# A change to a kernel

A Trainium2 kernel in raw Bass. Each change is traced through the code before it is run; then its result is given, and at the end why.

## The inputs

From the reference program:

~~~python
D_MODEL = 1024
BATCH = 1
SEQ = 1024
DEPTH = 1
N_META = 16
GRID_W = 64
BRANCH_W = D_MODEL // 2
D_MIX = 3 * BRANCH_W
NORM_EPS = 1e-6
NA_HD = 64
NA_HEADS = BRANCH_W // NA_HD
WIN_R = 8
WIN_C = 16
GLA_HEADS = 4
GLA_DV = BRANCH_W // GLA_HEADS
GLA_DK = GLA_DV // 2
GLA_KW = GLA_HEADS * GLA_DK
GLA_LR = 16
GLA_NORMALIZER = 16.0
GLA_CHUNK = 64
GLA_NORM_EPS = 1e-5
RW_N = 64
RW_HEADS = BRANCH_W // RW_N
RW_W_LORA = 64
RW_A_LORA = 64
RW_V_LORA = 32
RW_GN_EPS = 64e-5
CONV_W = 3
NA_COLS = 4 * BRANCH_W
GLA_COLS = 2 * GLA_KW + 2 * BRANCH_W + 2 * GLA_LR
RW_SHIFT_COLS = 3 * BRANCH_W + 2 * RW_W_LORA + 2 * RW_A_LORA
RW_COLS = RW_SHIFT_COLS + BRANCH_W
P_IN = NA_COLS + GLA_COLS + RW_COLS
_first_inputs = first_inputs
_narrow_inputs = first_inputs
DEPTH_2 = 2
N_MIXERS = 2
HEAD_DIM = 64
N_Q_HEADS = D_MODEL // HEAD_DIM
N_KV_HEADS = N_Q_HEADS // 4
GQA_GROUP = N_Q_HEADS // N_KV_HEADS
WINDOW = 128
BLOCK = 128
ROT_DIM = HEAD_DIM // 4
ROPE_THETA = 500000.0
def setup_inputs(seed=0):
    out = dict(first_inputs(seed))
    for name, value in second_inputs(seed + 1).items():
        if name != "x":
            out[name + "_2"] = value
    return out
def setup_inputs(seed=0):
    import zlib
    import numpy as np
    out = dict(_drawn_inputs(seed))
    spreads = {}
    factors = {'attn_sink_2': 64.0, 'lru_b_rgate_2': 55.421, 'lru_b_igate_2': 33.595}
    for name, (base, spread) in spreads.items():
        noise = np.random.default_rng([zlib.crc32(name.encode()), seed]).standard_normal(out[name].shape)
        drawn = base * np.exp(spread * noise) if base else spread * noise
        out[name] = __import__('jax').numpy.asarray(drawn.astype(out[name].dtype))
    for name, factor in factors.items():
        out[name] = (out[name] * factor).astype(out[name].dtype)
    return out
~~~

## The kernel

This version passes the check below. Parts that the changes do not touch are left out, as marked.

~~~python
from contextlib import ExitStack, contextmanager
import numpy as np
import concourse.bass as bass
from concourse import mybir
F32 = mybir.dt.float32
I32 = mybir.dt.int32
U32 = mybir.dt.uint32
ALU = mybir.AluOpType
ACT = mybir.ActivationFunctionType
AX = mybir.AxisListType
P = 128
D = 1024
KD = D // P
SEQ = 1024
META = 16
# ... lines 16 to 18 left out
COLS = X0 + SEQ
NT = SEQ // P
NC = SEQ // CH
# ... lines 22 to 24 left out
BW = 512
# ... lines 26 to 32 left out
RB = 4
# ... lines 34 to 36 left out
NE, FF, CAP = 16, 1024, 128
# ... lines 38 to 42 left out
        self.sem, self.n = sem, 0
    def up(self, by=1):
        self.n += by
        return self.sem, by
    def now(self):
        return self.sem, self.n
class Core:
    def __init__(self, nc, ctx):
        self.nc, self.phases = nc, 0
        self.constants_done = Tally(ctx.enter_context(nc.semaphore("constants_done")))
        self.first_in = [Tally(ctx.enter_context(nc.semaphore(f"first_in{i}"))) for i in range(2)]
# ... lines 54 to 62 left out
    def sb(self, name, shape, dt=F32):
        return self.own(name, shape, dt)
    def sem(self, name):
        t = Tally(self.ctx.enter_context(self.nc.semaphore(f"{name}_{self.number}")))
        self.tallies.append(t)
        return t
# ... lines 69 to 71 left out
        for first in [n for n in numbers if n - 1 not in numbers]:
# ... lines 73 to 82 left out
        st = Stage(k, sb, ctx)
# ... lines 84 to 86 left out
    gp, done = k.nc.gpsimd, k.constants_done
# ... lines 88 to 95 left out
        gp.affine_select(out=ap, in_=ap, compare_op=ALU.is_ge, fill=0.0, base=base, pattern=[[col, cols]],
                         channel_multiplier=part).then_inc(*done.up())
# ... lines 98 to 110 left out
    k.first = [sb(f"first_block{i}", [P, KD, P], F32) for i in range(2)]
# ... lines 112 to 117 left out
        xt, dump, stat = ([st.sb(f"{n}{u}", [P, w]) for u in range(4)]
                          for n, w in (("x_tile", D), ("squares", D), ("norm_stats", 2)))
        x_in = [st.sem(f"x_in{u}") for u in range(4)]
        eps = st.sb("norm_eps", [P, 1])
        g_in, zeroed, eps_set = st.sem("norm_g_in"), st.sem("hnT_zeroed"), st.sem("eps_set")
        squared, logged, rooted = st.sem("squared"), st.sem("logged"), st.sem("rooted")
        scaled, turned, stored = st.sem("scaled"), st.sem("turned"), st.sem("hnT_stored")
        n = NT + 1
        rows = [P] * NT + [META]
        col = [slice(X0 + t * P, X0 + (t + 1) * P) for t in range(NT)] + [slice(M0, X0)]
        src = [io["x"][0, t * P:(t + 1) * P, :] for t in range(NT)] + [io["meta"]]
# ... lines 129 to 137 left out
        def gpsimd(gp):
            gp.wait_ge(*k.constants_done.now())
            gp.memset(hnT[:, :, 0:M0], 0.0).then_inc(*zeroed.up())
# ... lines 141 to 157 left out
        def vector(ve):
            ve.memset(eps[:, :], 1e-6).then_inc(*eps_set.up())
            ve.wait_ge(g_in.sem, 16)
            for k in range(1, n + 2):
                if k <= n:
                    u, r = (k - 1) % 4, rows[k - 1]
                    ve.wait_ge(rooted.sem, k)
                    ve.tensor_scalar(xt[u][0:r, :], xt[u][0:r, :], stat[u][0:r, 1:2], None,
                                     ALU.mult).then_inc(*scaled.up())
                if k >= 2:
                    u, r = (k - 2) % 4, rows[k - 2]
                    ve.wait_ge(turned.sem, k - 1)
                    for half in range(2):
                        part = ps[2 * u + half][:, 0:512].rearrange("p (b t) -> p b t", b=4)[:, :, 0:r]
                        g = gcol[:, 4 * half:4 * half + 4].unsqueeze(2).broadcast_to([P, 4, r])
                        ve.tensor_tensor(hnT[:, 4 * half:4 * half + 4, col[k - 2]], part, g,
                                         ALU.mult).then_inc(*stored.up())
# ... lines 175 to 190 left out
def project(pe, ps, w, src, spans, banks, out_rows=P):
# ... lines 192 to 206 left out
def attention_branch(k, c, ps, io, hnT, mix, sb):
    nc = k.nc
    with stage(k, sb) as st:
        NP, RING, TILES = BW // P, 4, 16
# ... lines 211 to 222 left out
        ahead, low = [t.now() for t in k.first_in], st.sem("gla_low_cleared")
# ... lines 224 to 234 left out
        stat = [st.sb(f"na_stats{u}", [P, 4, 2]) for u in range(3)]
# ... lines 236 to 240 left out
        w_in = [st.sem(f"na_w_in{i}") for i in range(RING)]
        projected, copied, sig, gated = st.sem("projected"), st.sem("copied"), st.sem("gate_sigmoid"), st.sem("gated")
# ... lines 243 to 255 left out
        at = {}
# ... lines 257 to 274 left out
        def bank(i):
            return ps[2 * (i // 2 % 3) + i % 2]
# ... lines 277 to 624 left out
    keep = st.sb("keep", [P, 2, COLS])
    gp.memset(keep[:, :, :], 1.0).then_inc(*done.up())
    gp.wait_ge(*done.now())
    for d, at in ((0, 0), (1, CH - 1)):
# ... lines 629 to 643 left out
def gla_branch(k, c, ps, io, hnT, mix, sb):
    nc = k.nc
    with stage(k, sb) as st:
        PAIRS, GROUPS = 2, NC // RB
        w3, base = w_blocks(io["w_in"][0]), NA_COLS
        wb = [k.first[1]] + [st.sb(f"w_block{i}", [P, KD, P]) for i in range(1, 3)]
        wv, w_low, ahead = st.sb("w_values", [P, KD, 2 * P]), low_rank(k), k.first_in[0].now()
        gd, up = st.sb("gla_gd", [48, COLS]), st.sb("gla_up", [48, 2 * P])
        upb, ng, eps = st.sb("gla_up_bias", [P, 2, 2]), st.sb("gla_norm", [P, 1]), st.sb("gla_eps", [P, 1])
# ... lines 653 to 658 left out
        S = [st.sb(f"gla_state{d}", [P, NC + 2, P]) for d in range(2)]
# ... lines 660 to 662 left out
        w_in, v_in = [st.sem(f"gla_w_in{i}") for i in range(3)], st.sem("gla_v_in")
        made, emptied = st.sem("made"), [st.sem(f"emptied{b}") for b in range(3)]
        lowered, logged, logsig, summed = (st.sem(n) for n in ("lowered", "logged", "log_sigmoid", "summed"))
# ... lines 666 to 668 left out
        read, o_copied, squared, rooted, sig, gated, scaled, normed = (st.sem(n) for n in (
            "read", "o_copied", "squared", "rooted", "sigmoid", "gated", "scaled", "normed"))
        mix_out = [st.sem(f"mix_out{p}") for p in range(PAIRS)]
        keep = keep_masks(st, nc.gpsimd, g)
# ... lines 673 to 681 left out
        def bank(*name):
            return ps[number[name] % 3]
# ... lines 684 to 745 left out
        def gpsimd(gp):
            gp.wait_ge(*g.now())
            gp.memset(eps[:, :], 1e-5).then_inc(*g.up())
            gp.memset(mask[:, :, :], 1.0).then_inc(*g.up())
            for h in HALF:
                for d, sign in ((0, 1), (1, -1)):
                    gp.wait_ge(*g.now())
                    gp.affine_select(out=mask[h, d, :], in_=mask[h, d, :], compare_op=ALU.is_ge, fill=0.0, base=0,
                                     pattern=[[sign, CH]], channel_multiplier=-sign).then_inc(*g.up())
            for p in range(PAIRS):
                for d in range(2):
                    gp.wait_ge(*g.now())
                    gp.wait_ge(logged.sem, 4 * p + 2 * d + 2)
                    gp.memset(lw[d][:, 0:M0], 0.0).then_inc(*g.up())
# ... lines 760 to 1129 left out
def rwkv_branch(k, c, ps, io, hnT, mix, sb):
    nc = k.nc
    with stage(k, sb) as st:
        PAIRS, GROUPS, FULL = 4, 5, 4
        wb, ahead = k.first + [st.sb("w_block2", [P, KD, P])], [t.now() for t in k.first_in]
# ... lines 1135 to 1144 left out
        S, eps = st.sb("rw_state", [P, 2, CH]), st.sb("rw_eps", [P, 1])
# ... lines 1146 to 1151 left out
        w_in = [st.sem(f"rw_w_in{i}") for i in range(3)]
        projected, copied, mixed_in, ranked, lora, tanhed = (st.sem(n) for n in (
            "projected", "raw_copied", "convolved", "low_rank", "lora", "tanhed"))
        padded, summed, excluded, grown, first_grown, ended, alpha_k, alpha_meta = (st.sem(n) for n in (
            "padded", "summed", "excluded", "grown", "first_grown", "ended", "alpha_k", "alpha_meta"))
        squared, totalled, capped, rooted, keyed, scaled_r, built = (st.sem(n) for n in (
            "squared", "totalled", "capped", "rooted", "keyed", "scaled_r", "kb_ar_built"))
# ... lines 1159 to 1212 left out
        keep = keep_masks(st, nc.gpsimd, g)
# ... lines 1214 to 1270 left out
        def gpsimd(gp):
            for p in range(PAIRS):
                prepare_gpsimd(gp, p)
                for q in range(GROUPS):
                    group_gpsimd(gp, GROUPS * p + q)
# ... lines 1276 to 1618 left out
        def chain_tensor(pe, G, i):
# ... lines 1620 to 1627 left out
            at = (i, L.n - 1 - i)
# ... lines 1629 to 1906 left out
        def convolve(ve, out, blk, raw, copies):
            tap = lambda i: conv[:, i, blk:blk + 1]
            ve.wait_ge(copied.sem, copies)
            ve.tensor_scalar(out[:, s0], raw[:, 1 + M0:1 + COLS], tap(1), None, ALU.mult).then_inc(*mixed_in.up())
            ve.wait_ge(*mixed_in.now())
            ve.scalar_tensor_tensor(out[:, s0], raw[:, M0:COLS], tap(0), out[:, s0], ALU.mult, ALU.add).then_inc(*mixed_in.up())
# ... lines 1913 to 1915 left out
        def sums_vector(ve, p, d):
# ... lines 1917 to 1919 left out
            for ins in chunk_sums(ve, csum, sig_, keep, d):
                ins.then_inc(*summed.up())
# ... lines 1922 to 1951 left out
        def qpd_vector(ve, G):
            L = Lane(G)
            ve.wait_ge(q_made.sem, G + 1)
            for d in range(2):
                ve.tensor_tensor(L.Q[:, d], L.flat(2)[:, d], AR[d][:, L.cols(d), sr], ALU.add).then_inc(*q_ready.up())
# ... lines 1957 to 1968 left out
        def chain_vector(ve, G, i):
# ... lines 1970 to 1974 left out
            at = (i, L.n - 1 - i)
            ve.wait_ge(stepped.sem, FULL * L.F + i + 1)
            ve.wait_ge(ds_ready.sem, 2 * G + 2)
            for d in range(2):
                ve.scalar_tensor_tensor(S[:, d, :], s_bank[:, d, :],
                                        dec[L.p % 2][d][:, L.first[d] + at[d]:L.first[d] + at[d] + 1], L.ds[:, d, at[d], :],
# ... lines 1981 to 2022 left out
        def between_vector(ve, p):
            G, old, new = GROUPS * p - 1, p > 0, p < PAIRS
            if new:
                (excl0, _, excl1, _), raw_z, raw_x, (kx, kk, nrm), tmp = temps(p)
# ... lines 2027 to 2058 left out
            if new:
# ... lines 2060 to 2064 left out
                for j, (col, n) in enumerate(SPANS):
                    ve.wait_ge(totalled.sem, 3 * p + j + 1)
# ... lines 2067 to 2075 left out
            if new:
                convolve(ve, r, p, raw_x, copies_done(p, 1))
                ve.wait_ge(rooted.sem, 2 * p + 2)
# ... lines 2079 to 2105 left out
        def vector(ve):
# ... lines 2107 to 2113 left out
            for p in range(PAIRS):
# ... lines 2115 to 2155 left out
            between_vector(ve, PAIRS)
# ... lines 2157 to 2162 left out
def load_out_project(sp, src, blocks, w, wt, xt, src_in, w_in, taken, beside=lambda t: None):
    wv = w.rearrange("(b p) n -> p b n", p=P)
    def rows(t):
        sp.dma_start(xt[t % 4][:, :, :],
                     src[0:blocks, :, t * P:(t + 1) * P].rearrange("b p t -> p b t")).then_inc(*src_in[t % 4].up(16))
        beside(t)
    rows(0)
    for b in range(0, blocks, 2):
        sp.dma_start(wt[:, b:b + 2, :], wv[:, b:b + 2, :]).then_inc(*w_in[b // 2].up(16))
    for t in range(1, 4):
        rows(t)
    for t in range(4, NT):
        sp.wait_ge(taken.sem, 2 * (t - 3))
        rows(t)
def out_products(pe, ps, blocks, wt, xt, src_in, w_in, used, taken):
    for t in range(NT):
        u = t % 4
        pe.wait_ge(src_in[u].sem, 16 * (t // 4 + 1))
        if t >= 4:
            pe.wait_ge(taken.sem, 2 * (t - 3))
        for b in range(blocks):
            if t == 0 and b % 2 == 0:
                pe.wait_ge(w_in[b // 2].sem, 16)
            for h in range(2):
                m = pe.matmul(ps[2 * u + h][:, :], xt[u][:, b, :], wt[:, b, 512 * h:512 * h + 512], start=b == 0,
                              stop=b == blocks - 1)
        m.then_inc(*used.up())
# ... lines 2190 to 2292 stand in the diff
    turned, even, odd = st.sem("x_turned"), st.sem("x_even_copied"), st.sem("x_odd_copied")
    def part(i):
        return xT[:, 4 * (i % 2):4 * (i % 2) + 4, (i // 2) * P:(i // 2 + 1) * P], \
            ps[i % 8][:, :].rearrange("p (b t) -> p b t", b=4)
    def tensor(pe):
        for i in range(2 * NT):
            t, h = i // 2, i % 2
            if x_in and h == 0:
                pe.wait_ge(*x_in[t].now())
            if i >= 8:
                pe.wait_ge((odd if h else even).sem, i // 2 - 3)
            for b in range(4):
                m = pe.transpose(ps[i % 8][:, b * P:b * P + P], X[:, t, (4 * h + b) * P:(4 * h + b + 1) * P],
                                 c["ident"][:, :])
            m.then_inc(*turned.up())
        pe.wait_ge(even.sem, NT)
        pe.wait_ge(odd.sem, NT)
    def scalar(ac):
        for i in range(0, 2 * NT, 2):
            ac.wait_ge(turned.sem, i + 1)
            ac.activation(*part(i), ACT.Copy).then_inc(*even.up())
    def vector(ve):
        for i in range(1, 2 * NT, 2):
            ve.wait_ge(turned.sem, i + 1)
            ve.tensor_copy(*part(i)).then_inc(*odd.up())
# ... lines 2318 to 2320 left out
def windowed_attention(k, c, ps, io, X, mix, sb):
    nc = k.nc
    with stage(k, sb) as st:
        HQ, HD, PAIRS = 16, 64, 8
        xT = st.sb("xT", [P, KD, SEQ])
        weights = st.sb("a_weights", [P, KD, D])
        flat = weights[:, :, :].rearrange("p k c -> p (k c)")
        wk = flat[:, 0:2048].rearrange("p (k c) -> p k c", k=KD)
        wv = flat[:, 2048:4096].rearrange("p (k c) -> p k c", k=KD)
# ... lines 2330 to 2332 left out
        raw, tmp = (x[:, :, :].rearrange("p k c -> p (k c)") for x in k.first)
        y, ln_g, ln_b = (cos, sin), raw, tmp
        kT, qT = st.sb("ak", [P, 2, SEQ]), st.sb("aq", [P, PAIRS, SEQ])
        vt, oT = st.sb("av", [P, NT, 4 * HD]), xT
        s_sb, pT, stat = ([st.sb(f"a_{n}{u}", shape) for u in range(3)] for n, shape in (
# ... lines 2338 to 2347 left out
        out_made, out_taken, totalled, l_chain, meaned, squared, rooted, shifted, normed, scaled, stored = (st.sem(n) for n in (
            "out_made", "out_taken", "totalled", "ln_chain", "meaned", "squared", "rooted", "shifted", "normed", "scaled", "stored"))
        stored_last = st.sem("stored_last")
        items = [(i % 3, i // PAIRS, i % PAIRS) for i in range(NT * PAIRS)]
# ... lines 2352 to 2374 left out
        def setup_sync(sp):
# ... lines 2376 to 2380 left out
            sp.dma_start(wv, w3[:, :, HQ * HD + 256:HQ * HD + 512]).then_inc(*kv_in[1].up(16))
            wo = io["attn_w_o_2"][0].rearrange("(e h j p) n -> h e p j n", e=2, h=2, p=HD)
            def out_weights(e):
                for h, half in enumerate(HALF):
                    sp.dma_start(weights[half, 4 * e:4 * e + 4, :], wo[h, e]).then_inc(*o_in.up(16))
# ... lines 2386 to 2428 left out
        def turn_tensor(pe, s):
# ... lines 2430 to 2436 left out
            pe.matmul(turn_bank(s)[:, :], rot[:, :], raw[:, side(s)]).then_inc(*turned.up())
        def qkv_tensor(pe):
            for s in range(LATE + 1):
# ... lines 2440 to 2443 left out
                if s == 3:
                    pe.wait_ge(kv_in[1].sem, 16)
                    for t in range(NT):
                        if t >= 2:
                            pe.wait_ge(vtaken.sem, t - 1)
                        for d in range(KD):
                            x = pe.matmul(ps[6 + t % 2][:, 0:256], xT[:, d, t * P:(t + 1) * P], wv[:, d, :], start=d == 0,
                                          stop=d == KD - 1)
                        x.then_inc(*vmade.up())
        def copy_scalar(ac, s):
# ... lines 2454 to 2457 left out
            ac.activation(raw[:, side(s)], main_bank(s)[:, :], ACT.Copy).then_inc(*raw_copied.up())
# ... lines 2459 to 2465 left out
        def cos_vector(ve, s):
            ve.wait_ge(raw_copied.sem, s + 1)
            ve.tensor_tensor(part(ORDER[s]), raw[:, side(s)], cos[:, tokens_of(s)], ALU.mult).then_inc(*cosined.up())
# ... lines 2469 to 2481 left out
        def tensor(pe):
            pe.wait_ge(rotated.sem, LATE)
            pe.wait_ge(vtaken.sem, NT)
            for i in range(STEPS):
                if i in late_turn:
                    turn_tensor(pe, late_turn[i])
                if out_step(i):
# ... lines 2489 to 2492 left out
                    if b0 == 0:
                        pe.wait_ge(o_taken.sem, PAIRS * (t + 1))
                        if t:
                            pe.wait_ge(out_taken.sem, 2 * (t - 1) + half + 1)
                    for b in (b0, b0 + 1):
                        x = pe.matmul(ps[6 + half][:, :], oT[:, b, t * P:(t + 1) * P],
                                      weights[:, b, 512 * half:512 * half + 512], start=b == 0, stop=b == KD - 1)
# ... lines 2500 to 2528 left out
        def scalar(ac):
            ac.preload_act_table_set("natural_log_exp_and_others")
            ac.wait_ge(g.sem, g.n)
            for i in range(STEPS):
# ... lines 2533 to 2538 left out
                if 1 <= i < n + 1:
# ... lines 2540 to 2543 left out
                    for h in range(2):
                        ac.activation(s_sb[u][:, h, 0:w], s_sb[u][:, h, 0:w], ACT.Exp, bias=stat[u][:, 2 + h:3 + h],
                                      accum_out=stat[u][:, 4 + h:5 + h]).then_inc(*exped.up())
# ... lines 2547 to 2553 left out
                if t is not None:
# ... lines 2555 to 2557 left out
                    ac.activation(y[(t + 1) % 2][:, :], y[t % 2][:, :], ACT.Square, bias=lst[:, 3:4],
                                  accum_out=lst[:, 4:5]).then_inc(*squared.up())
                    ac.wait_ge(*squared.now())
                    ac.activation(lst[:, 4:5], lst[:, 4:5], ACT.Ln, bias=lst[:, 7:8], scale=1.0 / D).then_inc(*l_chain.up())
                    ac.wait_ge(*l_chain.now())
                    ac.activation(lst[:, 5:6], lst[:, 4:5], ACT.Exp, scale=-0.5).then_inc(*rooted.up())
# ... lines 2564 to 2568 left out
        def vector(ve):
            ve.wait_ge(g.sem, g.n)
            ve.wait_ge(rotated.sem, LATE)
            for i in range(STEPS):
                if 1 <= i < n + 1:
                    u = items[i - 1][0]
                    ve.wait_ge(exped.sem, 2 * i)
                    ve.reciprocal(stat[u][:, 6:8], stat[u][:, 4:6]).then_inc(*inverted.up())
# ... lines 2577 to 2581 left out
                if i < n:
# ... lines 2583 to 2585 left out
                    for h in range(2):
                        head = 8 * (pair // 4) + 4 * h + pair % 4
                        ve.tensor_tensor_reduce(s_sb[u][:, h, 0:width(qb)], ps[2 * u + h][:, 0:width(qb)],
                                                mask[:, m0:m0 + width(qb)], HD ** -0.5, sink[:, head:head + 1], ALU.add,
                                                ALU.max, stat[u][:, h:h + 1]).then_inc(*chain.up())
# ... lines 2591 to 2596 left out
                if out_step(i) and out_step(i)[2] == 6:
                    t, half, _ = out_step(i)
# ... lines 2599 to 2604 left out
                    ve.scalar_tensor_tensor(y[t % 2][:, s], X[:, t, s], ALPHA, ps[6 + half][:, :], ALU.mult, ALU.add,
                                            accum_out=lst[:, half:half + 1]).then_inc(*out_taken.up())
# ... lines 2607 to 2629 left out
        def gpsimd(gp):
            def set_sink(i):
                u, qb, pair = items[i]
                head = 8 * (pair // 4) + pair % 4
                gp.tensor_copy(s_sb[u][:, :, width(qb):width(qb) + 1],
                               sink[:, head:head + 5:4].unsqueeze(2)).then_inc(*sunk.up())
            gp.wait_ge(small_in.sem, 64)
            gp.wait_ge(g.sem, g.n)
            set_sink(0)
            for i in range(STEPS):
                if i + 1 < n:
                    if i >= 2:
                        gp.wait_ge(p_turned.sem, 2 * (i - 1))
                    set_sink(i + 1)
                t = norm_step(i, 4)
                if t is not None and t < NT - 1:
                    if t == 0:
                        gp.wait_ge(ln_in.sem, 32)
                    gp.wait_ge(scaled.sem, t + 1)
                    gp.tensor_tensor(X[:, t, :], y[t % 2][:, :], ln_b[:, :], ALU.add).then_inc(*stored.up())
# ... lines 2650 to 2659 left out
def lru(k, c, ps, io, X, mix, sb):
    nc = k.nc
    with stage(k, sb) as st:
# ... lines 2663 to 2666 left out
        raw, xc = st.sb("l_raw", [P, 2, SEQ + 3]), st.sb("l_xc", [P, 2, SEQ])
# ... lines 2668 to 2671 left out
        lst, eps = [st.sb(f"ln_stats{i}", [P, 7]) for i in range(2)], st.sb("ln_eps", [P, 1])
# ... lines 2673 to 2678 left out
        w_in, wg_in, wo_in, ln_in = [st.sem(f"l_w_in{i}") for i in range(3)], st.sem("l_wg_in"), st.sem("l_wo_in"), st.sem("ln_in")
        projected, raw_copied, convolved, gated_in, gates = (st.sem(n) for n in (
            "projected", "raw_copied", "convolved", "gates_in", "gates"))
        logged, scaled_in, decayed, tanhed, moved, united, rooted, first, scanned = (st.sem(n) for n in (
# ... lines 2683 to 2685 left out
        out_made, out_taken, totalled, meaned, squared, l_chain, rstd, scaled, stored = (st.sem(n) for n in (
# ... lines 2687 to 2702 left out
        def setup_vector(ve):
            e, s, s2, acc = (x[:, :, :] for x in sm)
# ... lines 2705 to 2728 left out
        def sync(sp):
            def block(m):
                n, kind, x = m // 4, m // 2 % 2, m % 2
                col = n * BLK + x * P + (0 if kind else D)
                if m >= 3:
                    sp.wait_ge(projected.sem, 2 * (m - 2))
                sp.dma_start(wb[m % 3][:, :, :], w3[:, :, col:col + P]).then_inc(*w_in[m % 3].up(16))
# ... lines 2736 to 2861 left out
        def vector(ve):
# ... lines 2863 to 2888 left out
            for n in range(N):
# ... lines 2890 to 2902 left out
                for u, (x, z) in enumerate(lanes):
                    at = 0 if z == 0 else SEQ - 1
# ... lines 2905 to 2916 left out
            for t in range(NT):
# ... lines 2918 to 2922 left out
                for h in range(2):
                    cols = slice(512 * h, 512 * h + 512)
# ... lines 2925 to 2937 left out
        def gpsimd(gp):
            for n in range(N):
                for x in range(2):
                    gp.wait_ge(scanned.sem, 4 * n + 2 * x + 2)
                    gp.tensor_tensor(rr[2 * x][:, :], rr[2 * x][:, :], rr[2 * x + 1][:, :], ALU.add).then_inc(*merged.up())
# ... lines 2943 to 2952 left out
def moe(k, c, ps, io, layer, X, rows, out, sb):
    nc = k.nc
    with stage(k, sb) as st:
# ... lines 2956 to 2960 left out
        raw = [st.sb(f"m_logits{i}", [NE, P]) for i in range(3)]
        affT, top = st.sb("m_aff", [NE, SEQ]), st.sb("m_top", [NE, CAP])
        at, atf = st.sb("m_top_at", [NE, CAP], U32), st.sb("m_top_at_float", [NE, CAP])
        gates, tokens = st.sb("m_gates", [P, NE]), st.sb("m_tokens", [P, NE], I32)
        stat, aff = [st.sb(f"m_st{i}", [P, 6]) for i in range(NT)], st.sb("m_aff_tiles", [P, NT, NE + 1])
# ... lines 2966 to 2984 left out
        mean, squared, varied, rooted, scaled, stored, out_done = (st.sem(n) for n in (
# ... lines 2986 to 2989 left out
        grown, y_out, eps = st.sem("grown"), [st.sem(f"y_rows_out{i}") for i in range(2)], st.sb("ln_eps", [P, 1])
        made, kept, joined, w_summed, x_summed = (st.sem(n) for n in (
            "products", "first_kept", "joined", "weights_summed", "tokens_summed"))
        SEVEN = range(3, NE - 1)
        PRODUCTS = ("11", "s4b22", "s2t2", "s1t1", "s3t3", "12b21", "22t4")
        JOINS = ("u2", "u4", "12", "u3", "22", "11", "21")
        W_SUMS = ("t1_0", "t1_1", "t1_2", "t1_3", "t2_0", "t2_1", "t3_0", "t3_1", "t2_2", "t2_3", "t3_2", "t3_3",
                  "t4_0", "t4_1", "t4_2", "t4_3")
        X_SUMS = ("s1", "s3", "s2", "s4")
        EARLY = 4
        half_rows = KD // 2
        def made_at(e, name):
            return len(PRODUCTS) * (e - SEVEN[0]) + PRODUCTS.index(name) + 1
        def joined_at(e, name):
            return len(JOINS) * (e - SEVEN[0]) + JOINS.index(name) + 1
        def w_summed_at(e, name):
            return len(W_SUMS) * (e - SEVEN[0]) + W_SUMS.index(name) + 1
        def x_summed_at(e, name):
            return len(X_SUMS) * (e - SEVEN[0]) + X_SUMS.index(name) + 1
# ... lines 3009 to 3018 left out
        x_sum = lambda i: chosen[:, 2 * i:2 * i + 2, :].rearrange("p a (b t) -> p (a b) t", t=CH)
        first_bank = lambda e: ps[2 if e % 2 == 0 else 0]
        third_bank = lambda e: ps[0 if e % 2 == 0 else 2]
        first_kept, u2, u3, c22 = junk
# ... lines 3023 to 3026 left out
        t2 = lambda j: X[:, j, :]
        t3 = lambda j: X[:, half_rows + j, :]
# ... lines 3029 to 3062 left out
                sp.wait_ge(made.sem, made_at(e, "s4b22"))
                for i in range(8, 12):
                    load(e + 1, i)
                sp.wait_ge(made.sem, made_at(e, "s1t1"))
# ... lines 3067 to 3149 left out
            def product(bank, tokens_, weights, parts=(0, 4)):
                for j in range(*parts):
                    for half in range(2):
                        m = pe.matmul(bank[tok[half], :], tokens_(j), weights(j)[:, 512 * half:512 * half + 512],
                                      start=j == 0, stop=j == 3)
                return m
            def x_quarter(e, r, down):
                return lambda j: x_blocks(e)[:, half_rows * down + j, tok[r]]
            def summed(i):
                return lambda j: x_sum(i)[:, j, :]
            def weight(e, q):
                return lambda j: quarter(e, q, j)
# ... lines 3162 to 3175 left out
                pe.wait_ge(x_summed.sem, x_summed_at(e, "s4"))
# ... lines 3177 to 3186 left out
                pe.wait_ge(joined.sem, joined_at(e, "u4"))
# ... lines 3188 to 3190 left out
                pe.wait_ge(joined.sem, joined_at(e, "u2"))
# ... lines 3192 to 3419 left out
            ve.tensor_reduce(aff[:, 0, NE:], c["after"][:, :], AX.X, ALU.add).then_inc(*numbered.up())
# ... lines 3421 to 3483 left out
                ve.wait_ge(made.sem, made_at(e, "s2t2"))
# ... lines 3485 to 3492 left out
            def join(e):
                ve.wait_ge(made.sem, made_at(e, "s2t2"))
                ve.wait_ge(kept.sem, e - SEVEN[0] + 1)
                ve.tensor_tensor(u2[:, :], ps[1][:, :], first_kept[:, :], ALU.add).then_inc(*joined.up())
                sum_fourth(e, 0)
                sum_fourth(e, 1)
                ve.wait_ge(made.sem, made_at(e, "s1t1"))
                ve.wait_ge(joined.sem, joined_at(e, "u2"))
                ve.tensor_tensor(c22[:, :], first_bank(e)[:, :], u2[:, :], ALU.add).then_inc(*joined.up())
                ve.wait_ge(joined.sem, joined_at(e, "u4"))
                ve.tensor_tensor(c12, ps[3][:, :], c22[:, :], ALU.add).then_inc(*joined.up())
                sum_fourth(e, 2)
                sum_fourth(e, 3)
                ve.wait_ge(made.sem, made_at(e, "s3t3"))
                ve.tensor_tensor(u3[:, :], third_bank(e)[:, :], u2[:, :], ALU.add).then_inc(*joined.up())
                ve.tensor_tensor(c22[:, :], third_bank(e)[:, :], c22[:, :], ALU.add).then_inc(*joined.up())
                ve.wait_ge(made.sem, made_at(e, "12b21"))
                ve.tensor_tensor(first_kept[:, :], first_bank(e)[:, :], first_kept[:, :],
                                 ALU.add).then_inc(*joined.up())
                ve.wait_ge(joined.sem, joined_at(e, "11"))
                ve.tensor_tensor(c12, c12, first_kept[:, :], ALU.mult).then_inc(*acted.up())
                ve.wait_ge(sig.sem, 2 * e + 1)
                ve.wait_ge(*acted.now())
                ve.tensor_tensor(hid[:, 0:512], hid[:, 0:512], c12, ALU.mult).then_inc(*acted.up())
                ve.wait_ge(made.sem, made_at(e, "22t4"))
                ve.tensor_tensor(c21, u3[:, :], ps[1][:, :], ALU.subtract).then_inc(*joined.up())
                ve.wait_ge(joined.sem, joined_at(e, "21"))
                ve.tensor_tensor(c22[:, :], c22[:, :], c21, ALU.mult).then_inc(*acted.up())
                ve.wait_ge(sig.sem, 2 * e + 2)
                ve.wait_ge(*acted.now())
                ve.tensor_tensor(hid[:, 512:1024], hid[:, 512:1024], c22[:, :], ALU.mult).then_inc(*acted.up())
                if e + 1 in SEVEN:
                    for j in range(4):
                        sum_first(e + 1, j)
                    sum_pairs(e + 1)
# ... lines 3528 to 3649 left out
                    gp.wait_ge(made.sem, made_at(e - 1, "s3t3"))
                gp.tensor_tensor(x_sum(0), a21, a22, ALU.add).then_inc(*x_summed.up())
                gp.tensor_tensor(x_sum(1), a11, a21, ALU.subtract).then_inc(*x_summed.up())
                gp.wait_ge(x_summed.sem, x_summed_at(e, "s1"))
                gp.tensor_tensor(x_sum(2), x_sum(0), a11, ALU.subtract).then_inc(*x_summed.up())
                gp.wait_ge(x_summed.sem, x_summed_at(e, "s2"))
# ... lines 3656 to 3706 left out
        eps_set = st.sem("eps_set")
# ... lines 3708 to 3721 left out
def phase(nc, k):
    @contextmanager
    def held():
        with ExitStack() as ctx:
            k.phases += 1
            yield lambda name, shape, dt, n=k.phases: ctx.enter_context(nc.sbuf_tensor(f"{name}_{n}", shape, dt))
# ... lines 3728 to 3732 left out
        ps = [ctx.enter_context(nc.psum_tensor(f"bank{i}", [P, 512], F32)) for i in range(8)]
# ... lines 3734 to 3783 left out
    io = {name: nc.dram_tensor(f"in_{name}", a.shape, mybir.dt.from_np(a.dtype), kind="ExternalInput").ap()
          for name, a in arrays.items()}
    out = nc.dram_tensor("out", (1, SEQ, D), F32, kind="ExternalOutput").ap()
    mix = nc.dram_tensor("mix", (12, P, SEQ), F32, kind="Internal").ap()
    rows = [nc.dram_tensor(name, (SEQ, D), F32, kind="Internal").ap() for name in ("x_rows", "y_rows")]
    program(nc, io, out, mix, rows)
    return _run(nc, [{f"in_{name}": a for name, a in arrays.items()}], core_ids=[0]).results[0]["out"]
~~~

## The check

Each version is built for the chip and then run in the instruction-level simulator with its race detector on. The run must end, and the outputs must be finite and agree with the reference within bounds. A version can fail by a data race, a semaphore race, a deadlock, NaN or inf, wrong values, a read of memory that it has not written, or a refusal by the build. The simulator fills memory that was never written with NaN and refuses most reads of bytes that still belong to an earlier tile. The race detector takes semaphore waits and drains, with what follows from them, as order. Queue order serves between TensorE's matmuls and transposes, except in the row-tile case below; on another engine it does not order a compute instruction's write after an earlier compute instruction's read, whatever the distance. It also counts as data races, when nothing orders them, two engines on one PSUM bank and 32-partition quadrant, reads included; two matmuls from different row tiles of one tiling mode into one bank and quadrant; and two Pool instructions in which different Q7 cores both read or both write the same 16 partitions, the cores being counted from each operand's start partition. A wait on an engine's compute instruction covers its earlier compute instructions. Most reads of SBUF or PSUM bytes last written under another tensor's name are refused, padding included.

## Change 1, to the kernel above

~~~diff
--- before.py
+++ after.py
@@ -2190,103 +2190,255 @@
 def block_one_out(k, ps, io, mix, X, sb):
     nc = k.nc
     with stage(k, sb) as st:
-        BLOCKS, TOGETHER = 12, 4
-        wt, first = st.sb("out_w", [P, BLOCKS, D]), st.sb("out_first", [P, BLOCKS, TOGETHER * P])
-        xt = [st.sb(f"out_in{i}", [P, BLOCKS, P]) for i in range(2)]
-        y, dump, g, eps = st.sb("h_tile", [P, D]), st.sb("squares", [P, D]), st.sb("final_g", [P, D]), st.sb("rms_eps", [P, 1])
-        xin = [st.sb(f"h_in{i}", [P, D]) for i in range(4)]
-        stat = [st.sb(f"out_stats{i}", [P, 4]) for i in range(2)]
+        BLOCKS, HALF_K, PAIRS = 12, 6, 4
+        wt, first = st.sb("out_w", [P, BLOCKS, D]), st.sb("out_first", [P, BLOCKS, 4 * P])
+        third = st.sb("out_third", [P, BLOCKS, 2 * P])
+        w_sum, x_sum = st.sb("out_w_sums", [P, 3, HALF_K, 512]), st.sb("out_in_sums", [P, 4, HALF_K, P])
+        kept, u4 = [st.sb(f"out_kept{i}", [P, 512]) for i in range(2)], st.sb("out_u4", [P, 512])
+        dump, g, eps = wt[:, 0, :], st.sb("final_g", [P, D]), st.sb("rms_eps", [P, 1])
+        h_rows = [st.sb(f"h_in{i}", [P, D]) for i in range(4)]
+        stat = [st.sb(f"out_stats{i}", [P, 4]) for i in range(NT)]
         w_first, mix_first = (x[:, :, :].rearrange("p k c -> p (k c)") for x in k.first)
         ahead = [t.now() for t in k.first_in]
         wv = io["w_out"][0].rearrange("(b p) n -> p b n", p=P)
-        w_in, mix_in = [st.sem(f"out_w_in{b}") for b in range(BLOCKS)], [st.sem(f"mix_in{b}") for b in range(BLOCKS)]
-        src_in, h_in, g_in = [st.sem(f"out_in{i}") for i in range(2)], [st.sem(f"h_in{i}") for i in range(4)], st.sem("final_g_in")
-        made, added, squared, totalled, logged, rooted, scaled, eps_set = (st.sem(n) for n in (
-            "made", "added", "squared", "totalled", "logged", "rooted", "scaled", "eps_set"))
+        w_in = [[st.sem(f"out_w_in{b}_{h}") for h in range(2)] for b in range(BLOCKS)]
+        mix_in, third_in, fourth_in = [st.sem(f"mix_in{b}") for b in range(BLOCKS)], st.sem("third_in"), st.sem("fourth_in")
+        h_in, g_in = [st.sem(f"h_in{i}") for i in range(4)], st.sem("final_g_in")
+        made, joined, w_summed, x_summed, copied = (st.sem(n) for n in (
+            "products", "joined", "weights_summed", "inputs_summed", "first_kept"))
+        squared, totalled, logged, rooted, scaled, eps_set = (st.sem(n) for n in (
+            "squared", "totalled", "logged", "rooted", "scaled", "eps_set"))
+        REST = ("s4b22", "s1t1", "s2t2", "s3t3", "22t4")
+        PRODUCTS = [(0, "11"), (1, "11"), (0, "12b21"), (1, "12b21")] + [(p, n) for p in range(2) for n in REST] + [
+            (p, n) for p in range(2, PAIRS) for n in ("11", "12b21", *REST)]
+        LATER = ("x12", "u2", "u4", "12", "u3", "22", "x22", "x21", "21")
+        JOINS = [(0, "x11"), (0, "11"), (1, "x11"), (1, "11")] + [(p, n) for p in range(2) for n in LATER] + [
+            (p, n) for p in range(2, PAIRS) for n in ("x11", "11", *LATER)]
+        W_SUMS = [f"{t}_{j}" for t in ("t1", "t2", "t3", "t4") for j in range(HALF_K)]
+        X_SUMS = ("s1", "s2", "s4", "s3")
+        BANK = {0: dict(zip(("11", "12b21", *REST), (0, 2, 4, 5, 6, 7, 2))),
+                1: dict(zip(("11", "12b21", *REST), (1, 3, 3, 4, 0, 5, 6))),
+                2: dict(zip(("11", "12b21", *REST), (7, 2, 1, 3, 0, 4, 5))),
+                3: dict(zip(("11", "12b21", *REST), (6, 2, 1, 7, 3, 0, 4)))}
+        FREED = {(0, "22t4"): (0, "11"), (1, "s4b22"): (1, "11"), (1, "s1t1"): (0, "x12"),
+                 (1, "s3t3"): (0, "u4"), (1, "22t4"): (0, "u2"), (2, "11"): (0, "22"), (2, "12b21"): (0, "21"),
+                 (2, "s1t1"): (1, "x12"), (2, "s2t2"): (1, "u2"), (2, "s3t3"): (1, "u4"),
+                 (2, "22t4"): (1, "22"), (3, "11"): (1, "21"), (3, "12b21"): (2, "11"), (3, "s4b22"): (2, "x12"),
+                 (3, "s2t2"): (2, "u4"), (3, "s3t3"): (2, "u2"), (3, "22t4"): (2, "22")}
+        KEPT = {(1, "s2t2"): 1, (2, "s4b22"): 2, (3, "s1t1"): 3}
+        def made_at(p, name):
+            return PRODUCTS.index((p, name)) + 1
+        def joined_at(p, name):
+            return JOINS.index((p, name)) + 1
+        def w_summed_at(name):
+            return W_SUMS.index(name) + 1
+        def x_summed_at(p, name):
+            return len(X_SUMS) * p + X_SUMS.index(name) + 1
+        bank = lambda p, name: ps[BANK[p][name]]
+        left, right = slice(0, 512), slice(512, 1024)
+        weight = lambda b, cols: w_first[:, cols] if b == 0 else wt[:, b, cols]
+        row_cols = lambda p, r: slice(256 * (p % 3 if p < 2 else 0) + P * r, 256 * (p % 3 if p < 2 else 0) + P * r + P)
+        rows_of = lambda p: third if p == 2 else first
+        block = lambda p, r, down: rows_of(p)[:, HALF_K * down:HALF_K * down + HALF_K, row_cols(p, r)]
         def sync(sp):
             def x_tile(t):
                 if t >= 4:
-                    sp.wait_ge(added.sem, 2 * (t - 3))
-                sp.dma_start(xin[t % 4][:, :], io["x"][0, t * P:(t + 1) * P, :]).then_inc(*h_in[t % 4].up(16))
-            for b in range(1, BLOCKS):
-                sp.dma_start(first[:, b, :], mix[b, :, 0:TOGETHER * P]).then_inc(*mix_in[b].up(16))
+                    sp.wait_ge(scaled.sem, t - 3)
+                sp.dma_start(h_rows[t % 4][:, :], io["x"][0, t * P:(t + 1) * P, :]).then_inc(*h_in[t % 4].up(16))
+            for b in (*range(1, BLOCKS), 0):
+                sp.dma_start(first[:, b, :], mix[b, :, 0:4 * P]).then_inc(*mix_in[b].up(16))
             for t in range(4):
                 x_tile(t)
             sp.dma_start(g[:, :], io["final_norm_g"].partition_broadcast(P)).then_inc(*g_in.up(16))
             for layer in range(2):
                 sp.dma_start(k.router[layer][:, :, :], io["moe_w_router_2"][layer].rearrange(
                     "(k p) e -> p k e", p=P)).then_inc(*k.router_in.up(16))
-            for t in range(TOGETHER, NT):
-                if t >= TOGETHER + 2:
-                    sp.wait_ge(made.sem, 2 * (t - 1))
-                sp.dma_start(xt[t % 2][:, :, :],
-                             mix[0:BLOCKS, :, t * P:(t + 1) * P].rearrange("b p t -> p b t")).then_inc(*src_in[t % 2].up(16))
+            sp.dma_start(third[:, :, :], mix[0:BLOCKS, :, 4 * P:6 * P].rearrange("b p t -> p b t")).then_inc(*third_in.up(16))
+            sp.wait_ge(made.sem, made_at(0, "22t4"))
+            sp.dma_start(first[:, :, 0:2 * P], mix[0:BLOCKS, :, 6 * P:8 * P].rearrange("b p t -> p b t")).then_inc(*fourth_in.up(16))
+            for t in range(4, NT):
                 x_tile(t)
             sp.wait_ge(*k.router_in.now())
         def tensor(pe):
-            def product(t, h, b):
-                at, cols = slice(t * P, (t + 1) * P), slice(512 * h, 512 * h + 512)
-                src = mix_first[:, at] if b == 0 else first[:, b, at] if t < TOGETHER else xt[t % 2][:, b, :]
-                return pe.matmul(ps[2 * (t % 4) + h][:, :], src, wt[:, b, cols] if b else w_first[:, cols], start=b == 0,
-                                 stop=b == BLOCKS - 1)
+            def raw(p, b):
+                name = "12b21" if b >= HALF_K else "11"
+                src = mix_first[:, row_cols(p, 0)] if b == 0 and p < 2 else rows_of(p)[:, b, row_cols(p, 0)]
+                m = pe.matmul(bank(p, name)[:, :], src, weight(b, left), start=b % HALF_K == 0, stop=b % HALF_K == HALF_K - 1)
+                if b % HALF_K == HALF_K - 1:
+                    m.then_inc(*made.up())
+            def product(p, name, tokens, weights):
+                if (p, name) in FREED:
+                    pe.wait_ge(joined.sem, joined_at(*FREED[p, name]))
+                if (p, name) in KEPT:
+                    pe.wait_ge(copied.sem, KEPT[p, name])
+                for j in range(HALF_K):
+                    m = pe.matmul(bank(p, name)[:, :], tokens[:, j, :], weights(j), start=j == 0, stop=j == HALF_K - 1)
+                m.then_inc(*made.up())
+            def summed(t):
+                return lambda j: w_sum[:, t - 2, j, :]
             for b in range(BLOCKS):
                 if b == 0:
                     pe.wait_ge(*ahead[0])
                     pe.wait_ge(*ahead[1])
                 else:
                     pe.wait_ge(mix_in[b].sem, 16)
-                    pe.wait_ge(w_in[b].sem, 16)
-                for t in range(TOGETHER):
-                    for h in range(2):
-                        m = product(t, h, b)
-                        if b == BLOCKS - 1:
-                            m.then_inc(*made.up())
-            for t in range(TOGETHER, NT):
-                pe.wait_ge(src_in[t % 2].sem, 16 * (t // 2 - 1))
-                for h in range(2):
-                    pe.wait_ge(added.sem, 2 * (t - 4) + h + 1)
-                    for b in range(BLOCKS):
-                        m = product(t, h, b)
-                    m.then_inc(*made.up())
+                    pe.wait_ge(w_in[b][0].sem, 16)
+                for p in range(2):
+                    raw(p, b)
+            for p in range(PAIRS):
+                if p >= 2:
+                    pe.wait_ge((third_in if p == 2 else fourth_in).sem, 16)
+                    product(p, "11", block(p, 0, 0), lambda j: weight(j, left))
+                    product(p, "12b21", block(p, 0, 1), lambda j: weight(HALF_K + j, left))
+                pe.wait_ge(x_summed.sem, x_summed_at(p, "s4"))
+                if p == 0:
+                    for j in range(HALF_K):
+                        pe.wait_ge(w_in[HALF_K + j][1].sem, 16)
+                product(p, "s4b22", x_sum[:, 3], lambda j: weight(HALF_K + j, right))
+                pe.wait_ge(w_summed.sem, w_summed_at("t1_5"))
+                product(p, "s1t1", x_sum[:, 0], lambda j: weight(j, right))
+                pe.wait_ge(w_summed.sem, w_summed_at("t2_5"))
+                product(p, "s2t2", x_sum[:, 1], summed(2))
+                pe.wait_ge(w_summed.sem, w_summed_at("t3_5"))
+                pe.wait_ge(x_summed.sem, x_summed_at(p, "s3"))
+                product(p, "s3t3", x_sum[:, 2], summed(3))
+                pe.wait_ge(w_summed.sem, w_summed_at("t4_5"))
+                product(p, "22t4", block(p, 1, 1), summed(4))
+        def sum_inputs(en, p):
+            a11, a12, a21, a22 = (block(p, r, down) for r in range(2) for down in range(2))
+            if p < 2:
+                for b in range(BLOCKS):
+                    en.wait_ge(mix_in[b].sem, 16)
+            else:
+                en.wait_ge((third_in if p == 2 else fourth_in).sem, 16)
+            if p:
+                en.wait_ge(made.sem, made_at(p - 1, "s1t1"))
+            en.tensor_tensor(x_sum[:, 0], a21, a22, ALU.add).then_inc(*x_summed.up())
+            en.wait_ge(x_summed.sem, x_summed_at(p, "s1"))
+            if p:
+                en.wait_ge(made.sem, made_at(p - 1, "s2t2"))
+            en.tensor_tensor(x_sum[:, 1], x_sum[:, 0], a11, ALU.subtract).then_inc(*x_summed.up())
+            en.wait_ge(x_summed.sem, x_summed_at(p, "s2"))
+            en.tensor_tensor(x_sum[:, 3], a12, x_sum[:, 1], ALU.subtract).then_inc(*x_summed.up())
+            if p:
+                en.wait_ge(made.sem, made_at(p - 1, "s3t3"))
+            en.tensor_tensor(x_sum[:, 2], a11, a21, ALU.subtract).then_inc(*x_summed.up())
         def vector(ve):
-            for t in range(NT):
-                s = stat[t % 2]
-                ve.wait_ge(h_in[t % 4].sem, 16 * (t // 4 + 1))
-                for h in range(2):
-                    c = slice(512 * h, 512 * h + 512)
-                    ve.wait_ge(made.sem, 2 * t + h + 1)
-                    if t:
-                        ve.wait_ge(squared.sem, 2 * t)
-                        ve.wait_ge(scaled.sem, t)
-                    ve.tensor_tensor(y[:, c], ps[2 * (t % 4) + h][:, :], xin[t % 4][:, c], ALU.add).then_inc(*added.up())
+            def sum_weights():
+                for j in range(HALF_K):
+                    if j:
+                        for h in range(2):
+                            ve.wait_ge(w_in[j][h].sem, 16)
+                    else:
+                        ve.wait_ge(*ahead[0])
+                        ve.wait_ge(*ahead[1])
+                    ve.tensor_tensor(weight(j, right), weight(j, right), weight(j, left), ALU.subtract).then_inc(*w_summed.up())
+                for j in range(HALF_K):
+                    ve.wait_ge(w_in[HALF_K + j][1].sem, 16)
+                    ve.wait_ge(w_summed.sem, w_summed_at(f"t1_{j}"))
+                    ve.tensor_tensor(w_sum[:, 0, j, :], weight(HALF_K + j, right), weight(j, right),
+                                     ALU.subtract).then_inc(*w_summed.up())
+                for j in range(HALF_K):
+                    ve.wait_ge(w_summed.sem, w_summed_at(f"t2_{j}"))
+                    ve.tensor_tensor(w_sum[:, 1, j, :], w_sum[:, 0, j, :], weight(j, left), ALU.subtract).then_inc(*w_summed.up())
+                for j in range(HALF_K):
+                    ve.wait_ge(w_in[HALF_K + j][0].sem, 16)
+                    ve.tensor_tensor(w_sum[:, 2, j, :], w_sum[:, 0, j, :], weight(HALF_K + j, left),
+                                     ALU.subtract).then_inc(*w_summed.up())
+            def join(out, a, b, op=ALU.add):
+                ve.tensor_tensor(out, a, b, op).then_inc(*joined.up())
+            def first_joins(p):
+                h = h_rows[2 * p % 4][:, left]
+                ve.wait_ge(h_in[2 * p % 4].sem, 16 * (p // 2 + 1))
+                ve.wait_ge(copied.sem, p + 1)
+                join(h, kept[p % 2][:, :], h)
+                ve.wait_ge(made.sem, made_at(p, "12b21"))
+                ve.wait_ge(joined.sem, joined_at(p, "x11"))
+                join(h, bank(p, "12b21")[:, :], h)
+            def finish(t):
+                s = stat[t]
                 ve.wait_ge(squared.sem, 2 * t + 2)
                 ve.tensor_tensor(s[:, 2:3], s[:, 0:1], s[:, 1:2], ALU.add).then_inc(*totalled.up())
                 if t == 0:
                     ve.wait_ge(g_in.sem, 16)
                 ve.wait_ge(rooted.sem, t + 1)
-                ve.scalar_tensor_tensor(X[:, t, :], y[:, :], s[:, 3:4], g[:, :], ALU.mult, ALU.mult).then_inc(*scaled.up())
+                ve.scalar_tensor_tensor(X[:, t, :], h_rows[t % 4][:, :], s[:, 3:4], g[:, :], ALU.mult,
+                                        ALU.mult).then_inc(*scaled.up())
+            def later_joins(p):
+                u, upper, lower = kept[p % 2], h_rows[2 * p % 4], h_rows[(2 * p + 1) % 4]
+                ve.wait_ge(made.sem, made_at(p, "s4b22"))
+                join(upper[:, right], bank(p, "s4b22")[:, :], upper[:, right])
+                ve.wait_ge(copied.sem, p + 1)
+                ve.wait_ge(made.sem, made_at(p, "s2t2"))
+                join(u[:, :], bank(p, "s2t2")[:, :], u[:, :])
+                ve.wait_ge(joined.sem, joined_at(p, "u2"))
+                join(u4[:, :], bank(p, "s1t1")[:, :], u[:, :])
+                ve.wait_ge(joined.sem, joined_at(p, "u4"))
+                join(upper[:, right], upper[:, right], u4[:, :])
+                if p:
+                    finish(2 * p - 1)
+                ve.wait_ge(made.sem, made_at(p, "s3t3"))
+                join(u[:, :], bank(p, "s3t3")[:, :], u[:, :])
+                join(u4[:, :], bank(p, "s3t3")[:, :], u4[:, :])
+                ve.wait_ge(joined.sem, joined_at(p, "22"))
+                ve.wait_ge(h_in[(2 * p + 1) % 4].sem, 16 * (p // 2 + 1))
+                join(lower[:, right], lower[:, right], u4[:, :])
+                join(lower[:, left], lower[:, left], u[:, :])
+                finish(2 * p)
+                ve.wait_ge(made.sem, made_at(p, "22t4"))
+                ve.wait_ge(joined.sem, joined_at(p, "x21"))
+                join(lower[:, left], lower[:, left], bank(p, "22t4")[:, :], ALU.subtract)
+            sum_inputs(ve, 0)
+            sum_weights()
+            first_joins(0)
+            first_joins(1)
+            for p in range(PAIRS):
+                if p >= 2:
+                    first_joins(p)
+                later_joins(p)
+            finish(NT - 1)
         def scalar(ac):
-            ac.preload_act_table_set("natural_log_exp_and_others")
-            for b in range(1, BLOCKS):
-                ac.dma_start(wt[:, b, :], wv[:, b, :]).then_inc(*w_in[b].up(16))
-            ac.wait_ge(eps_set.sem, 1)
-            for t in range(NT):
-                s = stat[t % 2]
-                for h in range(2):
-                    c = slice(512 * h, 512 * h + 512)
-                    ac.wait_ge(added.sem, 2 * t + h + 1)
-                    if t >= 2:
-                        ac.wait_ge(scaled.sem, t - 1)
-                    ac.activation(dump[:, c], y[:, c], ACT.Square, accum_out=s[:, h:h + 1]).then_inc(*squared.up())
+            def keep(p):
+                ac.wait_ge(made.sem, made_at(p, "11"))
+                if p >= 2:
+                    ac.wait_ge(joined.sem, joined_at(p - 2, "x21"))
+                ac.activation(kept[p % 2][:, :], bank(p, "11")[:, :], ACT.Copy).then_inc(*copied.up())
+            def squares(t, ready):
+                s = stat[t]
+                for h, name in ready:
+                    ac.wait_ge(joined.sem, joined_at(t // 2, name))
+                    cols = slice(512 * h, 512 * h + 512)
+                    ac.activation(dump[:, cols], h_rows[t % 4][:, cols], ACT.Square, accum_out=s[:, h:h + 1]).then_inc(*squared.up())
+            def root(t):
+                s = stat[t]
                 ac.wait_ge(totalled.sem, t + 1)
                 ac.activation(s[:, 2:3], s[:, 2:3], ACT.Ln, bias=eps[:, :], scale=1.0 / D).then_inc(*logged.up())
                 ac.wait_ge(*logged.now())
                 ac.activation(s[:, 3:4], s[:, 2:3], ACT.Exp, scale=-0.5).then_inc(*rooted.up())
-        nc.gpsimd.memset(eps[:, :], 1e-6).then_inc(*eps_set.up())
+            ac.preload_act_table_set("natural_log_exp_and_others")
+            for rows, h in ((range(1, HALF_K), 0), (range(HALF_K, BLOCKS), 0), (range(HALF_K, BLOCKS), 1), (range(1, HALF_K), 1)):
+                for b in rows:
+                    cols = slice(512 * h, 512 * h + 512)
+                    ac.dma_start(wt[:, b, cols], wv[:, b, cols]).then_inc(*w_in[b][h].up(16))
+            ac.wait_ge(eps_set.sem, 1)
+            keep(0)
+            keep(1)
+            for p in range(PAIRS):
+                squares(2 * p, ((0, "11"), (1, "12")))
+                root(2 * p)
+                squares(2 * p + 1, ((1, "x22"), (0, "21")))
+                if p + 1 in range(2, PAIRS):
+                    keep(p + 1)
+                root(2 * p + 1)
+        def gpsimd(gp):
+            gp.memset(eps[:, :], 1e-6).then_inc(*eps_set.up())
+            for p in range(1, PAIRS):
+                sum_inputs(gp, p)
+        gpsimd(nc.gpsimd)
         sync(nc.sync)
+        vector(nc.vector)
         tensor(nc.tensor)
         scalar(nc.scalar)
-        vector(nc.vector)
 def mixer_out(k, ps, io, mix, blocks, w, layer, X, sb):
     pass
 def transpose_x(nc, c, ps, X, xT, st, x_in=None):
~~~

### Trace

1. Hunks in the diff's order.
 - Allocations: `wt` and `first` stay. `third`, `w_sum`, `x_sum`, `kept[2]`, `u4`, `h_rows[4]` and `stat[8]` are new or renamed. `dump` becomes `wt[:, 0, :]`.
 - Semaphores: `w_in[12][2]`, `third_in`, `fourth_in`, `joined`, `w_summed`, `x_summed`, `copied`.
 - Tables: PRODUCTS, JOINS, BANK, FREED and KEPT, over banks 0..7.
 - `sync`: loads `first[:, 0]`, `third`, and columns 0:256 of `first` a second time.
 - `tensor`: seven products of six K blocks per pair of row tiles.
 - `sum_inputs`: on VectorE for p=0, on GpSimd for p=1..3.
 - `vector`: weight sums, joins and `finish`. `scalar`: `keep`, `squares`, `root`, and half-row weight DMAs.

2. Algebra. `sum_weights` gives T1=B12-B11 in place, T2=B22-T1, then `w_sum[:,1]`=T2-B11=B22-B12=T3, and `w_sum[:,2]`=T2-B21=T4. Inputs are S1=A21+A22, S2=S1-A11, S4=A12-S2, S3=A11-A21. The joins give C11=P11+P12, C12=U2+S1T1+S4B22, C22=U2+S3T3+S1T1 and C21=U3-A22T4, with U2=P11+S2T2. These are the right formulas. T1 rewrites only right halves, while `raw` reads only `left`.

3. Are the counts in emission order? `raw` increments at b=5 for p=0,1 and at b=11 for p=0,1, which matches PRODUCTS 1..4. REST follows as s4b22, s1t1, s2t2, s3t3, 22t4, as emitted. LATER is x12, u2, u4, 12, u3, 22, x22, x21, 21, as `later_joins` emits. `x_summed` follows s1, s2, s4, s3. All agree.

4. PSUM reuse.
 - p=0: 22t4 takes bank 2 after (0,"11") read it.
 - p=1: bank 3 waits (1,"11"), bank 4 (0,"x12"), bank 0 `copied`>=1, bank 5 (0,"u4"), bank 6 (0,"u2").
 - p=2: bank 7 waits (0,"22"), bank 2 (0,"21"), bank 1 `copied`>=2, bank 3 (1,"x12"), bank 0 (1,"u2"), bank 4 (1,"u4"), bank 5 (1,"22").
 - p=3: bank 6 waits (1,"21"), bank 2 (2,"11"), bank 1 (2,"x12"), bank 7 `copied`>=3, bank 3 (2,"u4"), bank 0 (2,"u2"), bank 4 (2,"22").
 Each wait names the last reader. Each join has at most one PSUM input, which is legal for VectorE.

5. Input tiles. `row_cols` gives 0:256 for p=0, 256:512 for p=1, and 0:256 of `third` and of the reloaded `first` for p=2,3. The reload waits for made (0,22t4). The PE had waited for `x_summed` s3 by then, so both p=0 users are finished. `mix_in[0]` is waited in `sum_inputs(ve, 0)`, so the earlier DMA into block 0 is also ordered. This closes.

6. `x_summed` has two incrementing engines: can the PE's wait for 4 be met by GpSimd? GpSimd's first increment waits for made (0,s1t1). That product waits for `w_summed` t1_5, issued on VectorE after all four p=0 input sums. GpSimd therefore starts only after count 4. For x_sum rewrites, slot 0 waits for s1t1, slot 1 for s2t2 (which also covers slot 3), and slot 2 for s3t3. The reads by s2 and s4 precede counts the PE waited on. This closes.

7. Deadlock. Tile 4 loads after scaled>=1, which `finish(0)` in `later_joins(0)` provides. Tile 5 needs `finish(1)`, in `later_joins(1)`. Tile 6 needs `finish(2)`, in `later_joins(1)`, before `first_joins(3)`. Tile 7 needs `finish(3)`, in `later_joins(2)`. ScalarE issues `keep(2)` before `root(3)`, and `first_joins(2)` needs `copied`>=3 before `finish(3)`. `keep(3)` stands before `root(5)` in the same way. There is no cycle.

8. ScalarE reuse. `dump` is written by each pair of Square instructions. Between tiles stands `root(t)`, whose `totalled` wait follows VectorE's wait for squared>=2t+2, so earlier writes are complete. `wt[:, 0, :]` has no DMA and no reader. `keep(p)` for p>=2 waits for (p-2,"x21"), the last reader of that `kept`.

9. Same-engine rewrites on VectorE. x11 reads `kept`, and u2 later overwrites it. `first_joins` waits for joined x11, which covers that read. The "u4" join reads `u` and u3 overwrites it, with `joined` u4 waited between. x22 reads `u4` and the next pair's "u4" write waits for that pair's u2, which is later on the queue. These close.

10. The remaining rewrite is `u4` by "22". The order is `ve.wait_ge(joined.sem, joined_at(p, "u4"))`, then `join(upper[:, right], upper[:, right], u4[:, :])`, then, only `if p:`, `finish(2 * p - 1)`, then a wait for made s3t3, the u3 join, and `join(u4[:, :], bank(p, "s3t3")[:, :], u4[:, :])`. Does anything cover the "12" join's read before this write? For p=1, `finish(1)` increments `totalled` after "12". ScalarE waits for it before `rooted`, and VectorE waits for `rooted`, so "12" is covered. p=2 and 3 follow the same chain.

11. For p=0 there is no `finish`. With JOINS numbers x11=1, 11=2, x11=3, 11=4, x12=5, u2=6, u4=7, 12=8, u3=9, 22=10, the last own wait is for 7 and stands before join 8. The only later wait is made (0,s3t3)=8. The PE reaches that product through `x_summed`, `w_summed`, `w_in` and `mix_in`. FREED and KEPT have no entry for p=0 except (0,"22t4"), which comes after and asks only for join 2. That wait can therefore be met before join 8 finishes. Join 10 writes all of `u4` while join 8's read of it is unordered. The wait for joined (0,"22") stands after the write. The check states that queue order on VectorE does not order a write after an earlier read at any distance. The Trainium skill's VectorE page describes a DRAIN between operations but warns that it is not a data-visibility fence and that same-engine dependences may need the semaphore.

12. Space: `wt` 48, `first` 24, `third` 12, `w_sum` 36, `x_sum` 12, `kept` 4, `u4` 2, `final_g` 4 and `h_in` 16 KiB make 158 KiB plus small tiles. What is held outside the stage is left out, so no total is formed.

13. Weighing. The algebra, counts, banks and progress close. One fault remains, the p=0 write-after-read on `u4` between joins 8 and 10, present on every schedule because no wait links the two. `moe`'s join "12" and its rewrite of `c22` have a similar shape, but the `sum_fourth` lines between them are left out, so they neither confirm nor clear this one, and some doubt remains. The forecast is a data race.

Verdict before the run: it fails with a data race (chance of passing: 37 in 100).

### Result

The version passed the check. It also gave the right result on a Trainium2 chip.

## Why change 1 passed

A near version failed with a data race:

~~~text
PsumBankConflict: PSUM bank conflict (core 0): DVE READ(bank0) and the earlier Activation READ(bank0) both use PSUM bank 0, partitions 0-31, and nothing orders them: the earlier instruction is Activation instruction #1054 and engine DVE is only synchronized with Activation instructions through #1031.
Prior Instruction I-17851 : ACT Activation wait:S[products_7]>=1 out=[dt.float32@out_kept0_7_set:[[512, 128], [1, 512]]] in=[dt.float32@bank0_set:[[512, 128], [1, 512]], 0, 1, 0] func=ActivationFunctionType.Copy  update:S[first_kept_7]++1
[cut]
~~~

From that version to this one (the hunks that bear on the fault; 5 others are left out):

~~~diff
--- before.py
+++ after.py
@@ -2351,6 +2351,7 @@
                 h = h_rows[2 * p % 4][:, left]
                 ve.wait_ge(h_in[2 * p % 4].sem, 16 * (p // 2 + 1))
+                ve.wait_ge(copied.sem, p + 1)
+                join(h, kept[p % 2][:, :], h)
                 ve.wait_ge(made.sem, made_at(p, "12b21"))
-                join(h, bank(p, "11")[:, :], h)
                 ve.wait_ge(joined.sem, joined_at(p, "x11"))
                 join(h, bank(p, "12b21")[:, :], h)
~~~

The easiest place to break is product 11, which two engines want. ScalarE copies it with `ac.activation(kept[p % 2][:, :], bank(p, "11")[:, :], ACT.Copy)`. VectorE then waits at `ve.wait_ge(copied.sem, p + 1)` and uses `join(h, kept[p % 2][:, :], h)`, so ScalarE is that product's only reader in PSUM.

The near version had `join(h, bank(p, "11")[:, :], h)` behind waits on `h_in` and `made` only. Its message reports a DVE read and an Activation read of bank 0, unordered. The printed prior instruction is `keep(0)`; the DVE side is likely the x11 join of pair 0. The rule, in the check and the Trainium skill's PSUM page, is that two engines may not share a bank and quadrant at once, reads included.

The bank reuse and the copy's place on its queue hold too. KEPT orders the reuse of banks 0, 1 and 7 after copies 1, 2 and 3. `keep(p + 1)` stands before `root(2 * p + 1)`: `first_joins(2)` needs `copied` at 3 before `finish(3)` can feed `root(3)`. With `keep(2)` after `root(3)` that would be a cycle (not run).

For the pair-0 rewrite of `u4`, the printed lines hold no semaphore wait that covers the earlier read. The pass shows it was not reported, but not by which rule.

The trace in hindsight. Step 11 went wrong. It took `join(u4[:, :], bank(p, "s3t3")[:, :], u4[:, :])` after `join(upper[:, right], upper[:, right], u4[:, :])` as a race that the detector would report. Its recount holds: the last own wait is for 7, before join 8, and no printed wait before join 10 covers join 8. What failed is the step from the check's stated wording to a report; the run disagrees with that reading, and the message does not explain it.

For the chip, step 11 cited only the visibility warning. The same VectorE page says the next operation does not start until the pipe empties, but adds that one that is not held starts earlier, so it supports the order of an earlier read and a later write only in part; its measured stale cases are all read-after-write. Step 13 then ranked the suspicion as present on every schedule, despite the similar `c22` shape in `moe`.

Step 4 checked bank reuse correctly but never asked whether `keep` and the x11 join share a bank, the real risk here. `join(h, kept[p % 2][:, :], h)` shows that they do not.

To carry over. When one engine copies a PSUM product out and another also needs it, check that the second reads the copy after the copy's semaphore, or that a semaphore orders the two reads of the bank, and that bank reuse and the copy's place on its queue follow. For the chip, weigh a same-engine VectorE write-after-read apart from the measured read-after-write hazard.
